# A change to a kernel

A Trainium2 kernel in raw Bass. Each change is traced through the code before it is run; then its result is given, and at the end why.

## The inputs

From the reference program:

~~~python
D_MODEL = 1024
BATCH = 1
SEQ = 512
DEPTH = 2
N_MIXERS = 4
D_FF = 2816
NORM_EPS = 1e-6
N_SUBLAYERS = 3
N_ADA = 3 * N_SUBLAYERS
POOL_WINDOWS = (2, 4, 8, 16)
POOL_GROUP = D_MODEL // len(POOL_WINDOWS)
POOL_MAX_W = max(POOL_WINDOWS)
FOX_HEADS = 16
FOX_HEAD_DIM = D_MODEL // FOX_HEADS
FOX_BLOCK = 128
S5_GROUP = 16
S5_GROUPS = D_MODEL // S5_GROUP
S5_STATE = 64
S5_DT_MIN = 1e-3
S5_DT_MAX = 1e-1
CONV_WIDTH = 3
LAYERS_PER_MIXER = tuple(len(range(m, DEPTH, N_MIXERS)) for m in range(N_MIXERS))
N_BRANCH = 4
BRANCH_WIDTH = 256
MLA_HEADS = 4
MLA_Q_LORA = 384
MLA_KV_LORA = 128
MLA_NOPE = 64
MLA_ROPE = 32
MLA_V = 64
FNET_GROUPS = 4
FNET_GROUP_DIM = 64
DIFF_HEADS = 4
DIFF_HEAD_DIM = 32
HGRN_HEADS = 4
HGRN_KEY_DIM = 64
HGRN_VAL_DIM = 64
HGRN_CHUNK = 64
D_FF_2 = -(-8 * D_MODEL // (3 * 256)) * 256
ROPE_THETA = 10000.0
Q_BLOCK = 128
EPS = 1e-6
IN_TOTAL = sum(IN_WIDTHS)
_drawn_inputs = setup_inputs
def setup_inputs(seed=0):
    out = dict(first_inputs(seed))
    for name, value in second_inputs(seed + 1).items():
        if name != "x":
            out[name + "_2"] = value
    return out
def setup_inputs(seed=0):
    import zlib
    import numpy as np
    out = dict(_drawn_inputs(seed))
    spreads = {}
    factors = {'norm_g': 3.896,
     'pool_scale': 3.194,
     'fox_q_gain': 8.0,
     'fox_k_gain': 8.0,
     'ln_mix_2': 3.004,
     'mla_g_qa_2': 8.0,
     'mla_g_kva_2': 8.0,
     'mla_g_qn_2': 8.0,
     'mla_g_kn_2': 8.0,
     'diff_g_qn_2': 8.0,
     'diff_g_kn_2': 8.0,
     'diff_g_sub_2': 33.15,
     'hgrn_g_on_2': 30.564,
     'ln_ffn_2': 4.047,
     'diff_lk2_2': 3.165}
    for name, (base, spread) in spreads.items():
        noise = np.random.default_rng([zlib.crc32(name.encode()), seed]).standard_normal(out[name].shape)
        drawn = base * np.exp(spread * noise) if base else spread * noise
        out[name] = jnp.asarray(drawn.astype(out[name].dtype))
    for name, factor in factors.items():
        out[name] = (out[name] * factor).astype(out[name].dtype)
    return out
~~~

## The kernel

This version passes the check below. Parts that the changes do not touch are left out, as marked.

~~~python
from contextlib import ExitStack
import numpy as np
import concourse.bass as bass
from concourse import mybir
F32 = mybir.dt.float32
F32R = mybir.dt.float32r
BF16 = mybir.dt.bfloat16
U8 = mybir.dt.uint8
ALU = mybir.AluOpType
ACT = mybir.ActivationFunctionType
AX = mybir.AxisListType
P = 128
S = 512
D = 1024
DC = D // P
# ... lines 16 to 20 left out
STAGES = 4
WORDS = 8 * P
DOWN_K = [(0, 8), (8, 8), (16, 6)]
ADA_COLS = 512
ADA_SLOTS = 8
ADA_FIRST = 2
# ... lines 27 to 29 left out
def vec_columns():
    col, at = {}, 0
    for name, n in [("c", 8), ("ada_b", 144), ("norm_g", 48), ("pool_scale", 8), ("ln_mix", 16), ("ln_ffn", 16),
# ... lines 33 to 35 left out
        col[name] = at
        at += n
# ... lines 38 to 45 stand in the diff
        self.pair = 0
        self.xchunk = 0
        self.norm = 0
        self.vec = 0
# ... lines 50 to 58 left out
        self.part = 0
# ... lines 60 to 66 left out
def build(nc, A, out):
    ctx = ExitStack()
    with ctx:
        def sem(name):
            return ctx.enter_context(nc.semaphore(name))
# ... lines 72 to 82 left out
        CH = S * 4
# ... lines 84 to 93 left out
        h_hi = at("h_hi", [P, DC * S], F32R, "h")
        h_lo = at("h_lo", [P, DC * S], F32R, "h", DC * CH)
# ... lines 96 to 105 left out
        ada_acc = at("ada_acc", [P, D], F32, "ada", 4 * ADA_COLS * 4)
        ada_first_acc = at("ada_first_acc", [P, ADA_FIRST * D], F32, "ada")
        sg = at("sg", [P, 2 * S], F32, "pairs")
        prod = at("prod", [P, 2 * S], F32, "pairs", 2 * CH)
        sq = at("sq", [P, 2 * S], F32, "pairs", 4 * CH)
        ssum = at("ssum", [P, S], F32, "stat")
        rstd = at("rstd", [P, S], F32, "stat", CH)
# ... lines 113 to 118 left out
        vec = small("vec", NVEC)
        consts = small("consts", NCONST)
# ... lines 121 to 126 stand in the diff
        sgain = small("sgain", 8)
        neglam = small("neglam", 4)
# ... lines 129 to 134 left out
        mod = small("mod", 18 * DC)
        cond = small("cond", DC)
        gain = small("gain", DC)
        coef = small("coef", DC)
# ... lines 139 to 147 stand in the diff
        w_loaded = [sem(f"w_loaded{i}") for i in range(STAGES)]
        w_hi_ready = sem("w_hi_ready")
        w_lo_ready = sem("w_lo_ready")
        unit_done = sem("unit_done")
        silu_ready = sem("silu_ready")
        prod_ready = sem("prod_ready")
        a_hi_ready = sem("a_hi_ready")
        a_ready = sem("a_ready")
        x_written = sem("x_written")
# ... lines 157 to 162 left out
        sq_ready = sem("sq_ready")
        ss_added = sem("ss_added")
        stat_ready = sem("stat_ready")
        ln_ready = sem("ln_ready")
        rstd_ready = sem("rstd_ready")
# ... lines 168 to 179 stand in the diff
        out_copied = sem("out_copied")
        out_stored = sem("out_stored")
        silu_c = sem("silu_c")
        z_ready = sem("z_ready")
# ... lines 184 to 243 left out
        def chunk(t, i, n=1):
            if isinstance(i, int):
                return t[:, i * S:(i + n) * S]
            return t[:, bass.ds(i * S, n * S)]
        def halves(t, i):
            return [t[:, i * S + a:i * S + a + S // 2] for a in (0, S // 2)]
# ... lines 250 to 271 left out
        def wk(i, m=1):
            return work[:, i * S:(i + m) * S]
# ... lines 274 to 280 left out
        FOX_Q, FOX_QH, FOX_K, FOX_KH, FOX_V, FOX_P, FOX_F, FOX_CUM = 0, 2, 4, 6, 8, 10, 18, 19
# ... lines 282 to 332 left out
        FNET_IN, FNET_SEQ, FNET_A, FNET_O = 28, 20, 10, 18
        MLA_UQ, MLA_UKV, MLA_Q, MLA_K, MLA_V, MLA_P = 14, 17, 5, 9, 18, 20
        DIFF_V, DIFF_ROPE, DIFF_O, DIFF_P = 6, 8, 10, 12
        H_Q, H_I, H_F, H_G, H_V, H_K, H_B, H_T, H_SUM, H_OUT = 0, 2, 4, 8, 10, 12, 16, 20, 26, 12
# ... lines 337 to 342 left out
        SCORES, TURNS = bank[0:3], (bank[4], bank[5])
# ... lines 344 to 397 left out
        def h_totals(i, h):
            if h == 1:
                return wk(H_F + i)
            first = H_T * S + 4 * (S - 2 * (S // h))
            return work[:, first + i * (S // h):first + (i + 1) * (S // h)]
        def h_all_totals(h):
            if h == 1:
                return wk(H_F, 4)
            first = H_T * S + 4 * (S - 2 * (S // h))
# ... lines 407 to 441 left out
        def ffn_weights(i):
            if i < 4:
# ... lines 444 to 449 stand in the diff
                return mod[:, v * DC:(v + 1) * DC]
            return zero
        ADA_IN = {0: 7, 1: 9}
        block = ctx.enter_context(nc.Block())
        @block.sync
        def _(sp):
            n = Tally()
            def load(src, rel, i=0, per=STAGES, shape=None):
                u = n.unit + rel
                if not (isinstance(i, int) and i == 0 and u < STAGES):
                    sp.wait_ge(w_hi_ready, per * i + u - STAGES + 1)
                    sp.wait_ge(w_lo_ready, per * i + u - STAGES + 1)
                k, cols = src.shape[0] // P, src.shape[1]
                slot = u % STAGES
                dst = stage[:, slot * WORDS:slot * WORDS + k * cols].rearrange("p (k c) -> p k c", k=k)
                sp.dma_start(dst, src.rearrange("(k p) c -> p k c", p=P)).then_inc(w_loaded[slot], 16)
            def ada_load(m, v, back=0):
# ... lines 467 to 471 left out
                k, half = m // 2, m % 2
# ... lines 473 to 476 left out
            def ffn(i):
# ... lines 478 to 492 left out
                count = ADA_IN.get(i, 0)
# ... lines 494 to 602 left out
        def _(act):
            n = Tally()
            def convert(rel, i=0, per=STAGES):
                u = n.unit + rel
                if isinstance(i, int) and u + per * i >= TOTAL_UNITS:
                    return
                slot = u % STAGES
                act.wait_ge(w_loaded[slot], 16 * (u // STAGES + 1) + 16 * (per // STAGES) * i)
                if not isinstance(i, int):
                    act.wait_ge(unit_done, per * i + u - 1)
                elif u + per * i >= 2 and u + per * i not in OWN_UNITS:
                    v = u + per * i
                    act.wait_ge(unit_done, v - 2 if OWN_UNITS & {v - 1, v - 2} else v - 1)
                nc.scalar.activation(weights(u, per * i)[0], stage[:, slot * WORDS:(slot + 1) * WORDS],
                                     ACT.Copy).then_inc(w_hi_ready, 1)
            def squares(d, i=0, per=0):
# ... lines 619 to 621 left out
                last = d + per * i == DC - 1
                if last:
                    nc.scalar.preload_act_table_set("natural_log_exp_and_others")
                if d + per * i >= 2:
                    act.wait_ge(ss_added, (DC - 1) * (n.xchunk // DC) + d + per * i - 1)
                if last:
                    (first, rest), (x_first, x_rest) = halves(sq, d % 2), halves(x, DC - 1)
                    act.wait_ge(x_half, n.norm + 1)
# ... lines 630 to 640 stand in the diff
                    nc.scalar.activation(r, r, ACT.Exp, scale=-0.5).then_inc((rstd_half, rstd_ready)[half], 1)
# ... lines 642 to 666 stand in the diff
                            nc.scalar.activation(chunk(sg, p % 2), GATE[p % 2][:], ACT.Silu).then_inc(silu_ready, 1)
                        else:
                            act.wait_ge(prod_ready, 2 * j + p + 1)
                            nc.scalar.activation(chunk(a_hi, 2 * j + c // 2), chunk(prod, p % 2), ACT.Copy) \
# ... lines 671 to 687 left out
            def project(kind, c, dst, rows=P, func=ACT.Copy, next_weights=True):
                rel = MIX_UNIT[kind, c]
                act.wait_ge(unit_done, n.unit + rel + 1)
                nc.scalar.activation(dst[0:rows], bank[(n.z - n.zbase) % 4][0:rows, :], func).then_inc(z_ready, 1)
                n.z += 1
                if next_weights:
                    convert(rel + 2)
# ... lines 695 to 700 left out
            def fill(f):
                rel, g = MIX_UNIT["gate", f], n.merge + f
# ... lines 703 to 925 left out
            def parts(dsts):
                for dst in dsts:
                    rows, cols = dst.shape
# ... lines 929 to 937 left out
            def recurrence(p):
# ... lines 939 to 955 left out
                for e in range(MASKED, len(LEVELS)):
# ... lines 957 to 959 left out
                    for hp in range(2):
# ... lines 961 to 963 left out
                        if h < P:
                            own = h_own(p, hp)
                            got = bank[2 * (e % 3) + hp][:].rearrange("p (b c) -> p b c", b=TB)
                            for i in range(P // h):
                                rows, cols = slice(i * h, (i + 1) * h), slice((i ^ 1) * h, ((i ^ 1) + 1) * h)
                                nc.scalar.activation(own[rows, :, cols], got[rows, :, cols], ACT.Copy) \
                                    .then_inc(hcopied, 1)
                        else:
                            for c in range(TB):
                                run = c * P // h ^ 1
                                nc.scalar.activation(h_chunk(p, hp, c)[:, run * h:(run + 1) * h], h_bank(e, hp, c),
                                                     ACT.Copy).then_inc(hcopied, 1)
# ... lines 976 to 978 left out
                nc.scalar.activation(wk(H_OUT + p), bank[4][:], ACT.Copy).then_inc(hout_copied, 1)
# ... lines 980 to 989 stand in the diff
                project("mla", 0, wk(0))
                parts([wk(FNET_O + c) for c in range(2)])
                act.wait_ge(z_ready, n.z)
                splits([wk(FNET_O + c) for c in range(2)], 0)
                for c in range(1, 4):
                    project("mla", c, wk(c))
# ... lines 996 to 1065 left out
            nc.scalar.activation(cond[:], vec[:, VEC["c"]:VEC["c"] + DC], ACT.Silu).then_inc(silu_c, 1)
            act.wait_ge(lb_steps, 1)
            nc.scalar.activation(lbw[:, 4:12], lbw[:, 4:12], ACT.Exp).then_inc(lb_steps, 1)
            for d in range(DC):
                act.wait_ge(x_in_t, d + 1)
                if d == DC - 1:
                    (first, rest), (t_first, t_rest) = halves(x, d), halves(bank[d % 4], 0)
                    nc.scalar.activation(first, t_first, ACT.Copy).then_inc(x_half, 1)
                    nc.scalar.activation(rest, t_rest, ACT.Copy).then_inc(x_written, 1)
                else:
                    nc.scalar.activation(chunk(x, d), bank[d % 4][:], ACT.Copy).then_inc(x_written, 1)
# ... lines 1077 to 1079 left out
            convert(0)
            convert(1)
# ... lines 1082 to 1087 stand in the diff
                elif step[0] == "ffn":
                    ffn(step[1])
                elif step[0] == "pool":
                    pool_mixer()
                elif step[0] == "fox":
# ... lines 1093 to 1099 left out
        def _(dve):
            n = Tally()
            chain = [0]
            def link(ins):
                chain[0] += 1
                ins.then_inc(dve_chain, 1)
                dve.wait_ge(dve_chain, chain[0])
            def convert(rel, i=0, per=STAGES):
                u = n.unit + rel
                if isinstance(i, int) and u + per * i >= TOTAL_UNITS:
                    return
                slot = u % STAGES
                hi, lo = weights(u, per * i)
                dve.wait_ge(w_hi_ready, per * i + u + 1)
                nc.vector.tensor_tensor(lo, stage[:, slot * WORDS:(slot + 1) * WORDS], hi.bitcast(F32),
                                        ALU.subtract).then_inc(w_lo_ready, 1)
            def ada_add(m, v=0):
                u = (n.vec - ADA_FIRST) * ADA_PER_VEC + m
                k, half = m // 2, m % 2
                dve.wait_ge(ada_loaded[m % ADA_SLOTS], 16 * (u // ADA_SLOTS + 1) + v * (ADA_PER_VEC // ADA_SLOTS) * 16)
                acc = ada_acc[:, half * ADA_COLS:(half + 1) * ADA_COLS]
                w = ada_slot(m)
                if k == 0:
                    if not (isinstance(v, int) and n.vec == ADA_FIRST and v == 0):
                        dve.wait_ge(mod_summed, n.vec - ADA_FIRST + 1 + v)
                    nc.vector.tensor_scalar(acc, w, cond[:, k:k + 1], None, ALU.mult).then_inc(ada_added, 1)
                else:
# ... lines 1127 to 1139 stand in the diff
                    dve.wait_ge(mod_ready, v + 2)
                    g = VEC["norm_g"] + s * DC
                    link(nc.vector.scalar_tensor_tensor(gain[:], mod[:, (v + 1) * DC:(v + 2) * DC], 1.0,
# ... lines 1143 to 1151 stand in the diff
                            pool_low(k - 2)
                        if k == 1:
                            convert(1)
# ... lines 1155 to 1186 stand in the diff
                    .then_inc(h_ready, 1)
            def coefficients(s):
                if s < 6:
                    v = (s // 3) * 9 + (s % 3) * 3 + 2
                    dve.wait_ge(mod_ready, v + 1)
                    half = 0.5 if s % 3 != 1 else 1.0
                    link(nc.vector.tensor_scalar(coef[:], mod[:, v * DC:(v + 1) * DC], 1.0, half, ALU.add, ALU.mult))
                else:
                    link(nc.vector.memset(coef[:], 1.0))
            def residual(d, y, i=0, per=0):
                cd = coef[:, d + per * i:d + per * i + 1]
                if d + per * i == DC - 1:
# ... lines 1199 to 1207 stand in the diff
                    if ada:
                        for m in range(adds[0]):
                            ada_add(m, j)
# ... lines 1211 to 1218 stand in the diff
                                dve.wait_ge(a_ready, 2 * j + p - 1)
                            nc.vector.tensor_tensor(chunk(prod, p % 2), chunk(sg, p % 2), UP[p % 2][:], ALU.mult) \
                                .then_inc(prod_ready, 1)
# ... lines 1222 to 1224 left out
                        if c % 2:
                            dve.wait_ge(a_hi_ready, 2 * j + p + 1)
                            nc.vector.tensor_tensor(chunk(a_lo, 2 * j + c // 2), chunk(prod, p % 2),
                                                    chunk(a_hi, 2 * j + c // 2).bitcast(F32),
                                                    ALU.subtract).then_inc(a_ready, 1)
                    if ada:
                        ada_finish(j)
                count = ADA_IN.get(i, 0)
# ... lines 1233 to 1268 left out
            def next_weights(kind, c):
                convert(MIX_UNIT[kind, c] + 2)
# ... lines 1271 to 1300 left out
                        ins = nc.vector.scalar_tensor_tensor(dst[0:it["rows"]], src[0:it["rows"]],
                                                             gn[0:it["rows"]], r, ALU.mult, ALU.mult)
# ... lines 1303 to 1411 left out
            def layer_products(l):
                a = VEC["lam"] + 4 * l
                link(nc.vector.tensor_tensor(neglam[:, 0:1], vec[:, a:a + 1], vec[:, a + 1:a + 2], ALU.mult))
                nc.vector.tensor_tensor(neglam[:, 1:2], vec[:, a + 2:a + 3], vec[:, a + 3:a + 4], ALU.mult) \
                    .then_inc(lam_steps, 1)
# ... lines 1417 to 1448 left out
            def recurrence(p):
                base = n.level // len(LEVELS)
                f = H_PASS[p]
                def longer(e):
# ... lines 1453 to 1457 left out
                    for chunk_, half, back in ((H_K, 0, 0), (H_K + 2, 1, 1), (H_B, 0, 1), (H_B + 2, 1, 0)):
                        if chunk_ == H_B:
                            dve.wait_ge(hscored, 2 * (n.level + e))
                        part = hv(wk(chunk_ + p), g)[:, :, half]
# ... lines 1462 to 1481 left out
                n.level += len(LEVELS)
# ... lines 1483 to 1491 stand in the diff
                splits([wk(FNET_O + c) for c in range(2)], 0)
                latents, compressed = mla_norms(l)
                next_weights("mla", 1)
                next_weights("mla", 2)
                dve.wait_ge(z_ready, n.z + 2)
# ... lines 1497 to 1499 left out
                dve.wait_ge(z_ready, n.z + 3)
# ... lines 1501 to 1504 left out
                dve.wait_ge(z_ready, n.z)
# ... lines 1506 to 1723 left out
            first = lbw[:, 4:8].rearrange("p (a c) -> p a c", a=2)
# ... lines 1725 to 1727 left out
            nc.vector.tensor_tensor(second, logits[:, :, 1], big, ALU.subtract).then_inc(lb_steps, 1)
# ... lines 1729 to 1733 left out
            for k in range(DC):
                dve.wait_ge(ada_first_loaded[k], 16)
                if k == 0:
                    ins = nc.vector.tensor_scalar(ada_first_acc[:], ada_first[:, k], cond[:, k:k + 1], None, ALU.mult)
                else:
                    dve.wait_ge(ada_first_added, k)
                    ins = nc.vector.scalar_tensor_tensor(ada_first_acc[:], ada_first[:, k], cond[:, k:k + 1],
                                                         ada_first_acc[:], ALU.mult, ALU.add)
                ins.then_inc(ada_first_added, 1)
# ... lines 1743 to 1749 stand in the diff
            for step in STAGE_ORDER:
                if step[0] == "norm":
                    norm(step[1])
                elif step[0] == "ffn":
# ... lines 1754 to 1763 left out
                    nc.vector.tensor_copy(work[:, t * D + g * S:t * D + (g + 1) * S],
                                          bank[(2 * t + g) % 4][:]).then_inc(out_copied, 1)
# ... lines 1766 to 1772 stand in the diff
                for a, k in enumerate(ks):
                    at_ = a * cols + col
                    wh, wl = high[:, at_:at_ + P], low[:, at_:at_ + P]
# ... lines 1776 to 1781 stand in the diff
                u = n.unit
                pe.wait_ge(w_lo_ready, u + 2)
                for k in range(DC):
                    pe.wait_ge(h_ready, (n.norm - 1) * DC + k + 1)
                    for a, dst in enumerate(dsts):
                        high, low = weights(u + a, 0)
                        wh, wl = (t[:, k * cols[a]:k * cols[a] + P] for t in (high, low))
                        nc.tensor.matmul(dst, wh, chunk(h_hi, k), start=k == 0, stop=False)
                        nc.tensor.matmul(dst, wh, chunk(h_lo, k), start=False, stop=False)
# ... lines 1791 to 1822 stand in the diff
                                    pe.wait_ge(prod_ready, p - 1)
                                first_pair([GATE[p % 2][:], UP[p % 2][:]])
                            continue
                        if not (isinstance(j, int) and j == 0 and p < 2):
                            if c % 2 == 0:
                                pe.wait_ge(silu_ready, 2 * j + p - 1)
                            else:
                                pe.wait_ge(prod_ready, 2 * j + p - 1)
# ... lines 1831 to 1833 left out
                count = ADA_IN.get(i, 0)
# ... lines 1835 to 1853 left out
            def free_bank():
                at_ = n.z - n.zbase
                if n.z:
                    pe.wait_ge(z_ready, n.z - 3 if at_ >= 4 else n.zbase)
                if at_ == 3:
                    pe.wait_ge(o_ready, n.opair)
                n.z += 1
                return bank[at_ % 4]
            def project(kind, c, cols=P):
                products(free_bank()[:], MIX_UNIT[kind, c], range(DC), h_hi, h_lo, True, True, cols=cols)
# ... lines 1864 to 1898 left out
                nc.tensor.matmul(bank[4 + n.item % 2][0:rows, :], it["ones"][0:rows, 0:rows], chunk(sq, q % 2)[0:rows],
                                 start=a == 0, stop=a == len(it["srcs"]) - 1).then_inc(gsum_done, 1)
# ... lines 1901 to 2044 left out
                    nc.tensor.matmul(bank[n.rot % 4][0:r["rows"], :], r["rot"], xc, start=True, stop=True) \
# ... lines 2046 to 2055 left out
            def recurrence(p, l):
# ... lines 2057 to 2092 left out
                        if c == TB - 1:
                            ins.then_inc(hout_done, 1)
# ... lines 2095 to 2101 stand in the diff
                pe.wait_ge(mix_loaded[l], 16 * 6)
                for t in range(TB):
                    def emit(b):
                        for c in range(2):
                            ins = nc.tensor.matmul(b[:, c * 256:(c + 1) * 256], wk(FNET_IN + c)[:, t * P:(t + 1) * P],
                                                   dft, start=True, stop=True)
# ... lines 2108 to 2114 stand in the diff
                        for m in range(2 * TB):
                            sin, t = m // TB, m % TB
# ... lines 2117 to 2210 left out
            def fox():
# ... lines 2212 to 2333 left out
                for d in range(2, DC):
                    if d >= 4:
                        pe.wait_ge(x_written, n.xchunk + d - 1)
# ... lines 2337 to 2340 left out
            for d in range(DC):
                if d >= 4:
                    pe.wait_ge(x_written, d - 3)
# ... lines 2344 to 2346 left out
                ins.then_inc(x_in_t, 1)
# ... lines 2348 to 2360 stand in the diff
                elif step[0] == "ffn":
                    ffn(step[1])
                elif step[0] == "pool":
                    pool_mixer()
                elif step[0] == "fox":
# ... lines 2366 to 2369 left out
            pe.wait_ge(x_written, n.xchunk)
# ... lines 2371 to 2393 left out
MIX_UNITS = [("fnet", 0), ("fnet", 1)] + [("mla", c_) for c_ in range(5)] + [("gate", f_) for f_ in range(0, 8)] + \
    [("diff", c_) for c_ in range(6)] + [("gate", f_) for f_ in range(8, 16)] + \
    [("hgrn", c_) for c_ in H_ORDER] + [("gate", f_) for f_ in range(16, 32)] + [("out", d_) for d_ in range(DC)]
MIX_UNIT = {what_: rel_ for rel_, what_ in enumerate(MIX_UNITS)}
# ... lines 2398 to 2403 left out
for at_, step_ in enumerate(STAGE_ORDER):
# ... lines 2405 to 2410 stand in the diff
    def put(name, a):
        a = np.asarray(a)
        t[VEC[name]:VEC[name] + a.shape[0], :a.shape[1]] = a
    for name in ("c", "ada_b", "norm_g", "pool_scale"):
        put(name, np.asarray(inp[name]).reshape(-1, P))
    for name in ("ln_mix", "ln_ffn", "mla_g_qa", "mla_g_kva"):
        put(name, np.asarray(inp[name + "_2"]).reshape(-1, P))
    put("fox_q", np.tile(np.asarray(inp["fox_q_gain"]), (1, 2)))
    put("fox_k", np.tile(np.asarray(inp["fox_k_gain"]), (1, 2)))
# ... lines 2420 to 2422 left out
    put("diff_qn", np.tile(np.asarray(inp["diff_g_qn_2"]), (1, 4)))
    put("diff_kn", np.tile(np.asarray(inp["diff_g_kn_2"]), (1, 4)))
    put("diff_sub", np.tile(np.asarray(inp["diff_g_sub_2"]), (1, 2)))
    put("hgrn_on", np.tile(np.asarray(inp["hgrn_g_on_2"]), (1, 2)))
# ... lines 2427 to 2430 left out
def constants():
    c = np.zeros((P, NCONST), np.float32)
    i = np.arange(P)
    def put(name, a):
        c[:a.shape[0], CONST[name]:CONST[name] + a.shape[1]] = a
# ... lines 2436 to 2438 left out
    put("blk32", i[:, None] // 32 == i[None] // 32)
    first = (i % 32) < 16
    rot = -1.0 * ((i[:, None] == i[None] + 16) & first[None]) + ((i[:, None] == i[None] - 16) & ~first[None])
    put("rot32", rot)
    rot96 = rot.copy()
# ... lines 2444 to 2449 stand in the diff
    t = np.arange(S)
# ... lines 2451 to 2482 left out
~~~

## The check

Each version is built for the chip and then run in the instruction-level simulator with its race detector on. The run must end, and the outputs must be finite and agree with the reference within bounds. A version can fail by a data race, a semaphore race, a deadlock, NaN or inf, wrong values, a read of memory that it has not written, or a refusal by the build. The simulator fills memory that was never written with NaN and refuses most reads of bytes that still belong to an earlier tile. The race detector takes semaphore waits and drains, with what follows from them, as order. Queue order serves between TensorE's matmuls and transposes, except in the row-tile case below; on another engine it does not order a compute instruction's write after an earlier compute instruction's read, whatever the distance. It also counts as data races, when nothing orders them, two engines on one PSUM bank and 32-partition quadrant, reads included; two matmuls from different row tiles of one tiling mode into one bank and quadrant; and two Pool instructions in which different Q7 cores both read or both write the same 16 partitions, the cores being counted from each operand's start partition. A wait on an engine's compute instruction covers its earlier compute instructions. Most reads of SBUF or PSUM bytes last written under another tensor's name are refused, padding included.

## Change 1, to the kernel above

~~~diff
--- before.py
+++ after.py
@@ -38,8 +38,8 @@
     return col, at
 VEC, NVEC = vec_columns()
 CONST = {"ident": 0, "ones": P, "blk64": 2 * P, "blk32": 3 * P, "rot32": 4 * P, "rot96": 5 * P, "mask": 6 * P,
-         "dft": 7 * P}
-NCONST = 9 * P
+         "dft": 7 * P, "eye32": 9 * P}
+NCONST = 9 * P + 32
 class Tally:
     def __init__(self):
         self.unit = 0
@@ -121,6 +121,7 @@
         ident, ones, blk64, blk32, rot32, rot96, mask = (
             consts[:, CONST[c]:CONST[c] + P] for c in ("ident", "ones", "blk64", "blk32", "rot32", "rot96", "mask"))
         dft = consts[:, CONST["dft"]:CONST["dft"] + 2 * P]
+        eye32 = consts[:, CONST["eye32"]:CONST["eye32"] + 32].rearrange("p (o i) -> p o i", o=1)
         negident_r = small("negident_r", 16, F32R)
         ident_bf = small("ident_bf", P, BF16)
         mask_bf = small("mask_bf", P, BF16)
@@ -139,9 +140,11 @@
         zero = small("zero", DC)
         eps = small("eps", 1)
         gs = small("gs", S)
+        mod_own = gs
         bank = [ctx.enter_context(nc.psum_tensor(f"bank{i}", [P, S], F32)) for i in range(8)]
         GATE, UP, Y, MODS = bank[0:2], bank[2:4], bank[4:6], bank[7]
         STATS = bank[6][:, 0:S // 2], bank[2][:, 0:S // 2]
+        RAW_STATS = bank[6][:, 0:S // 2], bank[3][:, 0:S // 2]
         consts_loaded = sem("consts_loaded")
         x_loaded = sem("x_loaded")
         consts_set = sem("consts_set")
@@ -168,12 +171,18 @@
         t_ready = sem("t_ready")
         h_hi_ready = sem("h_hi_ready")
         h_ready = sem("h_ready")
+        raw_hi_ready = sem("raw_hi_ready")
+        raw_ready = sem("raw_ready")
+        raw_done = sem("raw_done")
+        raw_scaled = sem("raw_scaled")
         ada_loaded = [sem(f"ada_loaded{i}") for i in range(ADA_SLOTS)]
         ada_added = sem("ada_added")
         ada_first_loaded = [sem(f"ada_first_loaded{k}") for k in range(DC)]
         ada_first_added = sem("ada_first_added")
         mod_summed = sem("mod_summed")
         mod_ready = sem("mod_ready")
+        mod_masked = sem("mod_masked")
+        mod_picked = sem("mod_picked")
         dve_chain = sem("dve_chain")
         x_in_t = sem("x_in_t")
         out_t = sem("out_t")
@@ -444,6 +453,9 @@
                 l, s = i // 2, i % 2
                 return A["ffn_w_in"][l, s], A["ffn_w_out"][l, s]
             return A["w_gate_up_2"][i - 4], A["w_down_2"][i - 4]
+        def norm_gain(s):
+            name = ("ln_mix", "ln_ffn")[s % 2]
+            return vec[:, VEC[name] + (s - 6) // 2 * DC:VEC[name] + ((s - 6) // 2 + 1) * DC]
         def shift_of(s):
             if s < 6:
                 v = (s // 3) * 9 + (s % 3) * 3
@@ -630,11 +642,15 @@
                     nc.scalar.activation(first, x_first, ACT.Square).then_inc(sq_half, 1)
                     act.wait_ge(x_written, per * i + e + 1)
                     nc.scalar.activation(rest, x_rest, ACT.Square).then_inc(sq_ready, 1)
-                    return
-                act.wait_ge(x_written, per * i + e + 1)
-                nc.scalar.activation(chunk(sq, d % 2), chunk(x, d + per * i), ACT.Square).then_inc(sq_ready, 1)
+                else:
+                    act.wait_ge(x_written, per * i + e + 1)
+                    nc.scalar.activation(chunk(sq, d % 2), chunk(x, d + per * i), ACT.Square).then_inc(sq_ready, 1)
+                if n.norm in RAW:
+                    k = d + per * i
+                    nc.scalar.activation(chunk(h_hi, k), chunk(x, k), ACT.Copy, scale=norm_gain(n.norm)[:, k:k + 1]) \
+                        .then_inc(raw_hi_ready, 1)
             def norm():
-                for half, (r, ss) in enumerate(zip(halves(rstd, 0), STATS)):
+                for half, (r, ss) in enumerate(zip(halves(rstd, 0), RAW_STATS if n.norm in RAW else STATS)):
                     act.wait_ge((stat_half, stat_ready)[half], n.norm + 1)
                     nc.scalar.activation(r, ss, ACT.Ln, scale=1.0 / D, bias=eps[:, 0:1]).then_inc(ln_ready, 1)
                     act.wait_ge(ln_ready, 2 * n.norm + half + 1)
@@ -642,25 +658,39 @@
                 n.norm += 1
             def shifted(high, k, shift):
                 bias = shift[:, k:k + 1]
+                t = sg
+                if n.norm - 1 in RAW:
+                    t = sq
+                    if k < DC - 1:
+                        act.wait_ge(raw_done, (DC - 1) * RAW.index(n.norm - 1) + k + 1)
+                    else:
+                        act.wait_ge(unit_done, n.unit + (3 if n.norm % 2 == 0 else 2))
                 if k == 0:
-                    (first, rest), (t_first, t_rest) = halves(high, 0), halves(sg, 0)
+                    (first, rest), (t_first, t_rest) = halves(high, 0), halves(t, 0)
                     act.wait_ge(t_half, n.norm)
                     nc.scalar.activation(first, t_first, ACT.Identity, bias=bias).then_inc(h_hi_half, 1)
                     act.wait_ge(t_ready, (n.norm - 1) * DC + 1)
                     nc.scalar.activation(rest, t_rest, ACT.Identity, bias=bias).then_inc(h_hi_ready, 1)
                     return
                 act.wait_ge(t_ready, (n.norm - 1) * DC + k + 1)
-                nc.scalar.activation(high, chunk(sg, k % 2), ACT.Identity, bias=bias).then_inc(h_hi_ready, 1)
+                nc.scalar.activation(high, chunk(t, k % 2), ACT.Identity, bias=bias).then_inc(h_hi_ready, 1)
             def normed(shift):
                 for k in range(DC):
                     shifted(chunk(h_hi, k), k, shift)
+                    if n.norm - 1 in RAW and k == 1:
+                        convert(3)
             def ffn(i):
                 def step_in(j):
                     for c in range(4):
                         p = n.pair + c // 2
                         act_u = n.unit + c
-                        convert(c + 2, j)
-                        if c % 2 == 0:
+                        raw = n.norm - 1 in RAW and isinstance(j, int) and j == 0
+                        if not raw or c >= 2:
+                            convert(c + 2, j)
+                        if c % 2 == 0 and raw:
+                            act.wait_ge(raw_scaled, RAW.index(n.norm - 1) // 2 * 2 + c // 2 + 1)
+                            nc.scalar.activation(chunk(sg, p % 2), chunk(sg, p % 2), ACT.Silu).then_inc(silu_ready, 1)
+                        elif c % 2 == 0:
                             act.wait_ge(unit_done, 4 * j + act_u + 1)
                             if not (isinstance(j, int) and j == 0 and p < 2):
                                 act.wait_ge(prod_ready, 2 * j + p - 1)
@@ -980,10 +1010,7 @@
             def mix(l):
                 n.zbase = n.z
                 n.table = "natural_log_exp_and_others"
-                convert(2)
-                project("fnet", 0, wk(FNET_IN), next_weights=False)
-                project("fnet", 1, wk(FNET_IN + 1), next_weights=False)
-                convert(3)
+                n.z += 2
                 act.wait_ge(lam_steps, 3 * l + 2)
                 nc.scalar.activation(neglam[:, 2:4], bank[7][:, 0:2], ACT.Exp).then_inc(lam_steps, 1)
                 parts([wk(FNET_A + t) for t in range(TB)])
@@ -1082,6 +1109,8 @@
             n.xchunk += DC
             for step in STAGE_ORDER:
                 if step[0] == "norm":
+                    if step[1] in RAW:
+                        convert(2)
                     norm()
                     if step[1] != 1:
                         normed(shift_of(step[1]))
@@ -1127,13 +1156,22 @@
                     dve.wait_ge(ada_added, v * ADA_PER_VEC + u - 1)
                     nc.vector.scalar_tensor_tensor(acc, w, cond[:, k:k + 1], acc, ALU.mult, ALU.add) \
                         .then_inc(ada_added, 1)
+            def own_sums(count, done):
+                sums = MODS[:, 0:count * 32].rearrange("p (c i) -> p c i", i=32)
+                own = mod_own[:, 0:count * 32].rearrange("p (c i) -> p c i", i=32)
+                nc.vector.tensor_tensor(own, sums, eye32.to_broadcast([P, count, 32]), ALU.mult) \
+                    .then_inc(mod_masked, 1)
+                dve.wait_ge(mod_masked, done)
+                nc.vector.tensor_reduce(mod_own[:, 0:count], own, AX.X, ALU.add).then_inc(mod_picked, 1)
+                dve.wait_ge(mod_picked, done)
             def ada_finish(v=0):
                 dve.wait_ge(mod_summed, n.vec - ADA_FIRST + v + 2)
+                own_sums(DC, n.vec - ADA_FIRST + v + 2)
                 col = (n.vec + v) * DC
                 dst = mod[:, col:col + DC] if isinstance(v, int) else mod[:, bass.ds(col, DC)]
                 b = vec[:, VEC["ada_b"] + col:VEC["ada_b"] + col + DC] if isinstance(v, int) else \
                     vec[:, bass.ds(col + VEC["ada_b"], DC)]
-                nc.vector.tensor_tensor(dst, MODS[:, 0:DC], b, ALU.add).then_inc(mod_ready, 1)
+                nc.vector.tensor_tensor(dst, mod_own[:, 0:DC], b, ALU.add).then_inc(mod_ready, 1)
             def norm(s):
                 if s < 6:
                     v = (s // 3) * 9 + (s % 3) * 3
@@ -1143,9 +1181,14 @@
                                                         vec[:, g:g + DC], ALU.add, ALU.mult))
                     g = gain
                 else:
-                    name = ("ln_mix", "ln_ffn")[s % 2]
-                    g = vec[:, VEC[name] + (s - 6) // 2 * DC:VEC[name] + ((s - 6) // 2 + 1) * DC]
+                    g = norm_gain(s)
                 shift = shift_of(s)
+                buf = sq if s in RAW else sg
+                if s in RAW:
+                    raw_low(DC - 1)
+                    if s % 2 == 0:
+                        layer_products((s - 6) // 2)
+                    convert(2)
                 def low(k):
                     if s == 1:
                         if k >= 2:
@@ -1155,32 +1198,49 @@
                         return
                     e = n.norm * DC + k
                     if k == 0:
-                        for half, (lo, t, hi) in enumerate(zip(halves(h_lo, 0), halves(sg, 0), halves(h_hi, 0))):
+                        for half, (lo, t, hi) in enumerate(zip(halves(h_lo, 0), halves(buf, 0), halves(h_hi, 0))):
                             dve.wait_ge((h_hi_half, h_hi_ready)[half], (n.norm, e)[half] + 1)
                             ins = nc.vector.scalar_tensor_tensor(lo, t, shift[:, 0:1], hi.bitcast(F32), ALU.add,
                                                                  ALU.subtract)
                         ins.then_inc(h_ready, 1)
                         return
                     dve.wait_ge(h_hi_ready, e + 1)
-                    nc.vector.scalar_tensor_tensor(chunk(h_lo, k), chunk(sg, k % 2), shift[:, k:k + 1],
+                    nc.vector.scalar_tensor_tensor(chunk(h_lo, k), chunk(buf, k % 2), shift[:, k:k + 1],
                                                    chunk(h_hi, k).bitcast(F32), ALU.add, ALU.subtract) \
                         .then_inc(h_ready, 1)
                 for k in range(DC):
                     if k >= 2:
                         dve.wait_ge(h_hi_ready if s == 1 else h_ready, n.norm * DC + k - 1)
                     if k == 0:
-                        for half, (t, xk, r) in enumerate(zip(halves(sg, 0), halves(x, 0), halves(rstd, 0))):
+                        for half, (t, xk, r) in enumerate(zip(halves(buf, 0), halves(x, 0), halves(rstd, 0))):
                             dve.wait_ge((rstd_half, rstd_ready)[half], n.norm + 1)
                             nc.vector.scalar_tensor_tensor(t, xk, g[:, 0:1], r, ALU.mult, ALU.mult) \
                                 .then_inc((t_half, t_ready)[half], 1)
                     else:
-                        nc.vector.scalar_tensor_tensor(chunk(sg, k % 2), chunk(x, k), g[:, k:k + 1], rstd[:],
+                        nc.vector.scalar_tensor_tensor(chunk(buf, k % 2), chunk(x, k), g[:, k:k + 1], rstd[:],
                                                        ALU.mult, ALU.mult).then_inc(t_ready, 1)
                     if k:
                         low(k - 1)
+                    if s in RAW and s % 2 == 0 and k in (2, 5):
+                        raw_fnet(k // 3)
+                    if s in RAW and k == 3:
+                        convert(3)
+                    if s in RAW and s % 2 and k == 5:
+                        raw_gate(0)
                 if s != 1:
                     low(DC - 1)
                 n.norm += 1
+            def raw_low(k):
+                g = norm_gain(n.norm)
+                dve.wait_ge(raw_hi_ready, DC * RAW.index(n.norm) + k + 1)
+                nc.vector.scalar_tensor_tensor(chunk(h_lo, k), chunk(x, k), g[:, k:k + 1], chunk(h_hi, k).bitcast(F32),
+                                               ALU.mult, ALU.subtract).then_inc(raw_ready, 1)
+            def raw_fnet(c):
+                dve.wait_ge(unit_done, n.unit + c + 1)
+                nc.vector.tensor_tensor(wk(FNET_IN + c), bank[c][:], rstd[:], ALU.mult).then_inc(z_ready, 1)
+            def raw_gate(p):
+                dve.wait_ge(unit_done, n.unit + 2 * p + 1)
+                nc.vector.tensor_tensor(chunk(sg, p), GATE[p][:], rstd[:], ALU.mult).then_inc(raw_scaled, 1)
             def pool_low(k):
                 dve.wait_ge(pooled_hi_ready, k + 1)
                 nc.vector.tensor_tensor(chunk(h_lo, k), bank[2 + k % 2][:], chunk(h_hi, k).bitcast(F32), ALU.subtract) \
@@ -1199,9 +1259,11 @@
                     for half, (xd, yd) in enumerate(zip(halves(x, DC - 1), (y[:, 0:S // 2], y[:, S // 2:S]))):
                         nc.vector.scalar_tensor_tensor(xd, yd, cd, xd, ALU.mult, ALU.add) \
                             .then_inc((x_half, x_written)[half], 1)
-                    return
-                nc.vector.scalar_tensor_tensor(chunk(x, d + per * i), y, cd, chunk(x, d + per * i),
-                                               ALU.mult, ALU.add).then_inc(x_written, 1)
+                else:
+                    nc.vector.scalar_tensor_tensor(chunk(x, d + per * i), y, cd, chunk(x, d + per * i),
+                                                   ALU.mult, ALU.add).then_inc(x_written, 1)
+                if n.norm in RAW and d + per * i:
+                    raw_low(d + per * i - 1)
             def ffn(i, s):
                 def step_in(j, ada):
                     adds = ADA_FIRST_ADDS if isinstance(j, int) else ADA_ADDS
@@ -1211,8 +1273,17 @@
                     for c in range(4):
                         p = n.pair + c // 2
                         u = n.unit + c
-                        convert(c + 2, j)
-                        if c % 2:
+                        raw = n.norm - 1 in RAW and isinstance(j, int) and j == 0
+                        if not raw or c >= 2:
+                            convert(c + 2, j)
+                        if raw and c == 1:
+                            dve.wait_ge(unit_done, u + 1)
+                            link(nc.vector.tensor_tensor(chunk(prod, 0), UP[0][:], rstd[:], ALU.mult))
+                            raw_gate(1)
+                            dve.wait_ge(silu_ready, p + 1)
+                            nc.vector.tensor_tensor(chunk(prod, 0), chunk(prod, 0), chunk(sg, 0), ALU.mult) \
+                                .then_inc(prod_ready, 1)
+                        elif c % 2:
                             dve.wait_ge(silu_ready, 2 * j + p + 1)
                             dve.wait_ge(unit_done, 4 * j + u + 1)
                             if not (isinstance(j, int) and j == 0 and p < 2):
@@ -1483,9 +1554,6 @@
                 fill(f + 1)
                 fill(f + 2)
             def mix(l, s):
-                layer_products(l)
-                next_weights("fnet", 0)
-                next_weights("fnet", 1)
                 layer_scalars(l)
                 next_weights("mla", 0)
                 n.z += 2 + TB + 1 + 2
@@ -1743,7 +1811,8 @@
             convert(0)
             convert(1)
             dve.wait_ge(mod_summed, 1)
-            nc.vector.tensor_tensor(mod[:, 0:ADA_FIRST * DC], MODS[:, 0:ADA_FIRST * DC],
+            own_sums(ADA_FIRST * DC, 1)
+            nc.vector.tensor_tensor(mod[:, 0:ADA_FIRST * DC], mod_own[:, 0:ADA_FIRST * DC],
                                     vec[:, VEC["ada_b"]:VEC["ada_b"] + ADA_FIRST * DC], ALU.add) \
                 .then_inc(mod_ready, ADA_FIRST)
             n.vec = ADA_FIRST
@@ -1766,7 +1835,7 @@
         @block.tensor
         def _(pe):
             n = Tally()
-            def products(dst, rel, ks, hi, lo, first, last, i=0, per=STAGES, cols=P, col=0, more=False):
+            def products(dst, rel, ks, hi, lo, first, last, i=0, per=STAGES, cols=P, col=0, more=False, done=None):
                 u = n.unit + rel
                 high, low = weights(u, per * i)
                 pe.wait_ge(w_lo_ready, per * i + u + 1)
@@ -1776,6 +1845,8 @@
                     nc.tensor.matmul(dst, wh, chunk(hi, k), start=first and a == 0, stop=False)
                     nc.tensor.matmul(dst, wh, chunk(lo, k), start=False, stop=False)
                     ins = nc.tensor.matmul(dst, wl, chunk(hi, k), start=False, stop=last and a == len(ks) - 1)
+                if done is not None:
+                    ins.then_inc(done, 1)
                 if not more:
                     ins.then_inc(unit_done, 1)
             def first_pair(dsts, cols=(P, P)):
@@ -1791,32 +1862,59 @@
                         ins = nc.tensor.matmul(dst, wl, chunk(h_hi, k), start=False, stop=k == DC - 1)
                         if k == DC - 1:
                             ins.then_inc(unit_done, 1)
+            def column_sums(acc, count):
+                for j in range(4):
+                    rows = slice(32 * j, 32 * j + 32)
+                    part = acc.rearrange("p (c q) -> p c q", q=P)[:, :, rows]
+                    ins = nc.tensor.matmul(MODS[rows, 0:count * 32], ones[:, 0:32], part, start=True, stop=True)
+                ins.then_inc(mod_summed, 1)
             def ada_sum(v=0):
                 pe.wait_ge(ada_added, (n.vec - ADA_FIRST + v + 1) * ADA_PER_VEC)
                 pe.wait_ge(mod_ready, n.vec + v)
-                for c in range(DC):
-                    ins = nc.tensor.matmul(MODS[:, c:c + 1], ada_acc[:, c * P:(c + 1) * P], ones[:, 0:1],
-                                           start=True, stop=True)
-                ins.then_inc(mod_summed, 1)
+                column_sums(ada_acc, DC)
             def busy_work(spare, count):
                 for _ in range(count):
                     nc.tensor.matmul(spare[:], ones, consts[:, 0:S], start=True, stop=True)
-            def norm():
+            def norm_sums(sums):
                 n.xchunk += DC
                 pe.wait_ge(ss_added, (DC - 1) * (n.norm + 1))
                 if n.norm:
                     pe.wait_ge(rstd_ready, n.norm)
-                for ss, most in zip(STATS, halves(ssum, 0)):
+                for ss, most in zip(sums, halves(ssum, 0)):
                     nc.tensor.matmul(ss, ones, most, start=True, stop=False)
-                for half, (ss, last) in enumerate(zip(STATS, halves(sq, (DC - 1) % 2))):
+                for half, (ss, last) in enumerate(zip(sums, halves(sq, (DC - 1) % 2))):
                     pe.wait_ge((sq_half, sq_ready)[half], (n.norm + 1, n.xchunk)[half])
                     nc.tensor.matmul(ss, ones, last, start=False, stop=True).then_inc((stat_half, stat_ready)[half], 1)
+            def norm():
+                norm_sums(STATS)
                 busy_work(bank[3], 3)
                 n.norm += 1
+            def raw_start(dsts):
+                r = RAW.index(n.norm)
+                def raw_products(rels, k):
+                    for rel in rels:
+                        products(dsts[rel], rel, (k,), h_hi, h_lo, k == 0, k == DC - 1, col=k * P, more=True,
+                                 done=unit_done if k == DC - 1 else raw_done if rel == len(dsts) - 1 else None)
+                for k in range(DC):
+                    if k == 4:
+                        norm_sums(RAW_STATS)
+                    pe.wait_ge(raw_ready, DC * r + k + 1)
+                    raw_products((0,), k)
+                for k in range(DC):
+                    raw_products(range(1, len(dsts)), k)
+                n.norm += 1
+            def first_normed(dst, rel):
+                for k in range(DC):
+                    pe.wait_ge(h_ready, (n.norm - 1) * DC + k + 1)
+                    products(dst, rel, (k,), h_hi, h_lo, k == 0, k == DC - 1, col=k * P, more=k < DC - 1)
             def ffn(i):
                 def step_in(j, ada):
                     for c in range(4):
                         p = n.pair + c // 2
+                        if isinstance(j, int) and j == 0 and n.norm - 1 in RAW:
+                            if c == 3:
+                                first_normed(UP[p % 2][:], c)
+                            continue
                         if isinstance(j, int) and j == 0 and c < 2:
                             if c == 0:
                                 if p >= 2:
@@ -2095,7 +2193,7 @@
                 n.level += len(LEVELS)
             def mix(l):
                 n.zbase = n.z
-                first_pair([free_bank()[:] for c in range(2)])
+                raw_start([free_bank()[:] for c in range(2)])
                 pe.wait_ge(lam_steps, 3 * l + 1)
                 nc.tensor.matmul(bank[7][:, 0:2], ones, neglam[:, 0:2], start=True, stop=True).then_inc(lam_steps, 1)
                 pe.wait_ge(z_ready, n.z)
@@ -2108,7 +2206,7 @@
                         return ins
                     part(emit)
                 turned_in = n.z
-                project("mla", 0)
+                first_normed(free_bank()[:], MIX_UNIT["mla", 0])
                 pe.wait_ge(z_ready, turned_in)
                 for c in range(2):
                     def emit(b):
@@ -2348,13 +2446,14 @@
             pe.wait_ge(consts_set, 1)
             def first_modulation():
                 pe.wait_ge(ada_first_added, DC)
-                for c in range(ADA_FIRST * DC):
-                    ins = nc.tensor.matmul(MODS[:, c:c + 1], ada_first_acc[:, c * P:(c + 1) * P], ones[:, 0:1],
-                                           start=True, stop=True)
-                ins.then_inc(mod_summed, 1)
+                column_sums(ada_first_acc, ADA_FIRST * DC)
             n.vec = ADA_FIRST
             for step in STAGE_ORDER:
                 if step[0] == "norm":
+                    if step[1] in RAW:
+                        if step[1] % 2:
+                            raw_start([GATE[0][:], UP[0][:], GATE[1][:]])
+                        continue
                     norm()
                     if n.norm == 1:
                         first_modulation()
@@ -2405,6 +2504,7 @@
     if step_[0] in ("fox", "mix") or step_[0] == "ffn" and step_[1] >= 2:
         OWN_UNITS.add(sum(UNITS_OF[s_[0]] for s_ in STAGE_ORDER[:at_]) + 1)
 N_NORMS = sum(s[0] == "norm" for s in STAGE_ORDER)
+RAW = (6, 7, 8, 9)
 TOTAL_UNITS = sum(UNITS_OF[s[0]] for s in STAGE_ORDER)
 def vec_table(inp):
     t = np.zeros((NVEC, P), np.float32)
@@ -2444,6 +2544,7 @@
     rot96[:64] = rot96[:, :64] = rot96[96:] = rot96[:, 96:] = 0
     put("rot96", rot96)
     put("mask", np.where(i[:, None] >= i[None], 0.0, -1e30))
+    put("eye32", i[:, None] % 32 == i[None, :32])
     f = 2 * np.pi * (i[:, None] * i[None] % 64) / 64
     scale = (i[:, None] // 64 == i[None] // 64) / np.sqrt(64.0 * S)
     put("dft", np.concatenate([np.cos(f) * scale, np.sin(f) * scale], 1))
~~~

### Trace

**Step 1. Hunks in order.**
- `CONST`/`NCONST`: `eye32` takes 32 columns at 9·P; it gets a view `[p, 1, 32]`.
- `mod_own = gs`; `RAW_STATS` takes bank 6 and bank 3 where `STATS` has 6 and 2.
- New semaphores: `raw_hi_ready`, `raw_ready`, `raw_done`, `raw_scaled`, `mod_masked`, `mod_picked`.
- `norm_gain(s)` is factored out.
- ACT: `squares` also writes `h_hi`; `shifted` reads `sq` in RAW norms and waits `raw_done` or `unit_done`; `normed`, `ffn`, `mix` and the norm step move `convert(2)` and `convert(3)`; two fnet projections go.
- DVE: `own_sums`, `norm` with `buf`, `raw_low`, `raw_fnet`, `raw_gate`, `residual`, ffn c = 1; `layer_products` moves.
- PE: `products(done=)`, `column_sums`, `norm_sums`, `raw_start`, `first_normed`; mix, ffn and norm steps follow.
- `RAW = (6, 7, 8, 9)`; `put("eye32")`.

**Step 2. Column sums.** Matmul j has stationary `ones[:, 0:32]`, moving `[128, count, 32]` and output `MODS[32j:32j+32, 0:count*32]`. With count = 16 that is 512 fp32, exactly one bank; with 8 it is 256. Row m of quadrant j holds sum_p acc[p, 128c+32j+i] at column 32c+i. The mask `i % 32 == i'` keeps i = p % 32, so the reduce gives column 128c+p, as before. The start partitions are 0, 32, 64 and 96. Each `start=True` clears only its own quadrant, as the PSUM page has it. All four use the full 128 rows, so they are not different row tiles.

**Step 3. Does the in-place reduce spoil its input?** Output c lands at column c after columns 32c..32c+31 are read, and c ≤ 32c. Mask to reduce is ordered by `mod_masked`, reduce to add by `mod_picked`. Done values are 1, then n.vec−2+v+2 = 2, 3, ..., one increment each. The next mask write needs the add's read finished: `ada_sum` waits `mod_ready, n.vec + v` before raising `mod_summed`, and DVE waits on that. `ADA_IN` 7 + 9 inside ffn 0 and 1 plus the first two gives all 18 vectors. Other users of `gs` are left out. `eye32` is filled by `constants()`.

**Step 4. Raw operands.** After norm 5, `n.norm` is 6 on ACT, DVE and PE. `squares(k)` waits for x chunk k, then writes `h_hi` chunk k and raises `raw_hi_ready` to 8r+k+1. `residual(d)` calls `raw_low(d-1)`, and `norm` starts with `raw_low(7)`. ACT `squares(d-1)` needs x chunk d−1, which DVE wrote before, so no cycle shows; the `ss_added` issuer is left out. Is `h_hi` still being read? In ffn the down products read the a buffers. In mix the `out` units' source is in left-out lines and is not guessed. The gates' reads precede `x_written` through PE order and `unit_done`.

**Step 5. PE raw start, mix, r = 0, first unit U.** Banks 0 and 1 come from `free_bank`. The first loop runs rel 0 for k = 0..3, then `norm_sums`, then k = 4..7, and `unit_done` becomes U+1. The second loop runs rel 1: k = 0..6 raise `raw_done` to 1..7, and k = 7 raises `unit_done` to U+2. With three destinations only rel 2 raises `raw_done`, again seven times, so (DC−1)·index+k+1 matches. `more=True` avoids a double increment.

**Step 6. Is `h_hi` overwritten too soon?** ACT `shifted(k)` waits `raw_done` k+1, after the last destination's product on chunk k. Rel 0 finished wholly earlier. At k = 7 it waits `unit_done` U+3 for odd s (`n.norm` even) and U+2 for even s, which fits. DVE `low(k)` writes `h_lo` behind `h_hi_ready`, or `h_hi_half` for the first half, both of which follow that wait.

**Step 7. Could the norm phase deadlock?** ACT: `convert(2)`, Ln/Exp, `shifted(0)`, `shifted(1)`, `convert(3)`, `shifted(2)`. v = U+2 sees OWN unit U+1 and waits `unit_done` U; v = U+3 waits U+1, met by rel 0. DVE: `raw_low(7)`, `convert(2)`, k = 0 on rstd, k = 1 with `low(0)`, k = 2 with `low(1)` and `raw_fnet(0)`, k = 3 with `low(2)` then `convert(3)`. `low(2)` needs `shifted(2)`, which is behind ACT's `convert(3)`; that one needs nothing from DVE beyond what DVE issues up to `raw_low(7)`, U's weights among it, and the SP load, which waits for w_lo count U. PE rel 2 needs `w_lo_ready` U+3, given by DVE `convert(2)` before its rstd wait. No cycle.

**Step 8. `sq` as buffer.** DVE writes sq chunk 0 after `rstd_half`, hence after PE's `ss_added` wait. Chunk 1, read by PE as `last`, is rewritten at k = 1 after `rstd_ready`, so both stat matmuls are complete. From k = 2 the `h_ready` wait covers DVE's own read and, through `h_hi_ready`, ACT's.

**Step 9. Banks.** Bank 3 holds statistics. In mix, the parts that may take bank 3 follow `pe.wait_ge(z_ready, n.z)`, now met by `raw_fnet`, which comes after `rstd_ready`. In ffn, bank 3 is UP[1], written by `first_normed` after `h_ready`. Banks 0, 1 and 2 at `raw_start` lose the old `silu_ready`/`prod_ready` waits. The first `raw_ready` comes from a DVE instruction that waited on ACT, so it covers all earlier reads on both engines. The PSUM rule that engines be kept apart by bank and quadrant holds there.

**Step 10. `z_ready` from two engines.** ACT's earlier increments precede `raw_hi_ready`; DVE then adds two; ACT's next increment follows a PE part that waited for both. ACT's `n.z += 2` keeps the count. The removed conversions 2 and 3 each return exactly once on each engine, and `mla 0` continues with 4.

**Step 11. ffn, pairs 0 and 1.** `raw_gate(0)` waits U+1 and writes sg 0; ACT waits `raw_scaled` base+1 and applies Silu in place. DVE c = 1 waits U+2, writes prod 0 = UP·rstd and links; `raw_gate(1)` waits U+3 and writes sg 1; then it waits `silu_ready` p+1 and multiplies. ACT c = 2 waits base+2. Bases 0 and 2 come from index 1 and 3 halved and doubled. `n.pair` advances by 22, so parity is even and the fixed banks fit. UP[1] uses normalised h and needs no rstd. At j = 1, PE's wait on `silu_ready` also covers `raw_gate`'s read of GATE.

**Step 12. Values and lambda.** For s ≥ 6 the shift is zero, so rstd factors out of the product per column. `layer_products` now precedes ACT and PE's `lam_steps` waits by more, with the same counts. The fnet output goes to `wk(28)` and `wk(29)` before unit U+1 ends; the placement of the own weights is left out.

**Step 13. Forecast.** No fault is found in the printed lines. The riskiest access is ACT's rewrite of `h_hi` during the raw products, closed by `act.wait_ge(raw_done, ...)` and the `unit_done` wait at k = 7. What remains is unseen aliasing: the source of the `out` units, `gs`, and the own weights. A pass is expected.

Verdict before the run: it passes the check (chance of passing: 74 in 100).

### Result

The version passed the check. It also gave the right result on a Trainium2 chip.

## Why change 1 passed

A near version deadlocked:

~~~text
DeadlockException: Deadlock detected!
simulate(): machine quiescent with 18 timeline(s) still parked — deadlock:
  core 0 I-1197: parked on SemWait { wait: SyncWait { sync_type: semaphore, id: 107, ant_name: Some("w_hi_ready"), wait_mode: sem_ge_imm, wait_value: Some(313), wait_reg: None }, receive_overhead_ns: 0 }
  core 0 I-16177: parked on SemWait { wait: SyncWait { sync_type: semaphore, id: 161, ant_name: Some("z_ready"), wait_mode: sem_ge_imm, wait_value: Some(27), wait_reg: None }, receive_overhead_ns: 12 }
[cut]
~~~

From that version to this one:

~~~diff
--- before.py
+++ after.py
@@ -678,5 +678,5 @@
                 for k in range(DC):
                     shifted(chunk(h_hi, k), k, shift)
-                    if n.norm - 1 in RAW and n.norm % 2 == 0 and k == 1:
+                    if n.norm - 1 in RAW and k == 1:
                         convert(3)
             def ffn(i):
@@ -1012,5 +1012,4 @@
                 n.table = "natural_log_exp_and_others"
                 n.z += 2
-                convert(3)
                 act.wait_ge(lam_steps, 3 * l + 2)
                 nc.scalar.activation(neglam[:, 2:4], bank[7][:, 0:2], ACT.Exp).then_inc(lam_steps, 1)
~~~

The place most easily broken is the `w_hi_ready` handshake inside a RAW norm. DVE's `norm` issues `convert(3)` at k == 3, before the products for k = 4 to 7 and before `raw_fnet(1)` at k == 5. It therefore needs ACT's own `convert(3)` by then. ACT has it in `normed`, under `if n.norm - 1 in RAW and k == 1`, ahead of `shifted` 2 to 7. It waits only for the staged weights and `unit_done` U+1, which rel 0 gives.

The near version added `n.norm % 2 == 0`. In `shifted`, `n.norm` is s+1, so norms 6 and 8 skipped the call there, and ACT converted only in `mix`, after `shifted(7)`. DVE then stands at `w_hi_ready` before raising `t_ready` for k = 4; ACT stands in `shifted(4)` on that count. This is a cycle.

The message fits: 313 is likely the `w_hi_ready` count that DVE's `convert(3)` of the first mix waits for. SP's `load` of the unit four later waits for the same count, so the printed line may be either one. `z_ready` at 27 is likely PE's wait for both fnet results, the second of which never comes. The message names no engine. The deciding rule, that a wait blocks everything behind it on its in-order queue, follows from the code's order and the skill pages' strict FIFO for ScalarE and VectorE. The chip result stated is for the passing version; the near one on a chip is not run.

The trace in hindsight. Step 7 decided it: it orders ACT's `convert(3)` before `shifted(2)` and DVE's before the k = 4 product, and checks the `unit_done` waits at U and U+1.

Step 12 is false in "goes to `wk(28)` and `wk(29)` before unit U+1 ends". `raw_fnet(1)` waits `unit_done` at `n.unit + 2`, so `wk(29)` is written after unit U+1 ends; only `wk(28)` can be earlier.

Steps 3 (`gs`), 4 (`ss_added`, source of the `out` units) and 12 (own weights) rested on left-out lines. The pass settles those doubts for the checker's run, and the chip result was right too.

To carry over. When weight conversions move into a norm that two in-order engines run in lockstep, place each one on both queues and check that the producer's call precedes its first wait on anything the consumer issues after its own call, for odd and even norms alike.
